# A change to a kernel

A Trainium2 kernel in raw Bass. Each change is traced through the code before it is run; then its result is given, and at the end why.

## The inputs

From the reference program:

~~~python
D_MODEL = 1024
BATCH = 1
SEQ = 512
DEPTH = 2
HEAD_DIM = 64
D_FF = 4 * D_MODEL
RMS_EPS = 1e-6
RWKV_HEADS = 8
RWKV_WIDTH = RWKV_HEADS * HEAD_DIM
RWKV_DECAY_LORA = 64
RWKV_A_LORA = 64
RWKV_GATE_LORA = 128
RWKV_GN_EPS = 6.4e-4
RWKV_SIZES = (RWKV_WIDTH, RWKV_WIDTH, RWKV_WIDTH, RWKV_DECAY_LORA, RWKV_A_LORA, RWKV_GATE_LORA)
RWKV_COLS = sum(RWKV_SIZES)
GDN_HEADS = 8
GDN_WIDTH = GDN_HEADS * HEAD_DIM
GDN_CONV = 4
GDN_CHUNK = 64
GDN_SIZES = (3 * GDN_WIDTH, GDN_HEADS, GDN_HEADS, GDN_WIDTH)
GDN_COLS = sum(GDN_SIZES)
EVEN_COLS = RWKV_COLS + GDN_COLS
EVEN_MIX_WIDTH = RWKV_WIDTH + GDN_WIDTH
DSA_HEADS = 8
DSA_KV_HEADS = 2
DSA_GROUP = DSA_HEADS // DSA_KV_HEADS
DSA_WIDTH = DSA_HEADS * HEAD_DIM
IDX_HEADS = 8
IDX_DIM = 64
DSA_TOPK_MAX = 256
DSA_Q_BLOCK = 128
MOBA_HEADS = 8
MOBA_WIDTH = MOBA_HEADS * HEAD_DIM
MOBA_BLOCK = 256
MOBA_TOPK = 3
MOBA_Q_BLOCK = 32
ODD_COLS = sum(ODD_SIZES)
ODD_MIX_WIDTH = DSA_WIDTH + MOBA_WIDTH
~~~

The reference program's inputs, by name, type and shape:

~~~text
x: float32 [1, 512, 1024]
norm1_g: float32 [2, 1024]
norm2_g: float32 [2, 1024]
mlp_w1: float32 [2, 1024, 4096]
mlp_w2: float32 [2, 4096, 1024]
ev_w_in: float32 [1, 1024, 3856]
ev_w_out: float32 [1, 1024, 1024]
rwkv_mu: float32 [1, 1792]
rwkv_w0: float32 [1, 512]
rwkv_w2: float32 [1, 64, 512]
rwkv_a0: float32 [1, 512]
rwkv_a2: float32 [1, 64, 512]
rwkv_g2: float32 [1, 128, 512]
rwkv_k_k: float32 [1, 512]
rwkv_k_a: float32 [1, 512]
rwkv_r_k: float32 [1, 8, 64]
rwkv_lnx_w: float32 [1, 512]
rwkv_lnx_b: float32 [1, 512]
gdn_conv_w: float32 [1, 4, 1536]
gdn_a_log: float32 [1, 8]
gdn_dt_bias: float32 [1, 8]
gdn_norm_w: float32 [1, 64]
od_w_in: float32 [1, 1024, 2888]
od_w_out: float32 [1, 1024, 1024]
dsa_q_norm: float32 [1, 64]
dsa_k_norm: float32 [1, 64]
idx_k_ln_w: float32 [1, 64]
idx_k_ln_b: float32 [1, 64]
moba_q_norm: float32 [1, 64]
moba_k_norm: float32 [1, 64]
~~~

## The kernel

This version passes the check below. Parts that the changes do not touch are left out, as marked.

~~~python
from contextlib import ExitStack, contextmanager
import numpy as np
import concourse.bass as bass
from concourse import mybir
F32 = mybir.dt.float32
F32R = mybir.dt.float32r
I32 = mybir.dt.int32
ALU = mybir.AluOpType
ACT = mybir.ActivationFunctionType
AX = mybir.AxisListType
P = 128
SEQ = 512
D = 1024
DFF = 4096
HD = 64
KT = D // P
TT = SEQ // P
W = SEQ
NH = 8
PAIRS = NH // 2
# ... lines 21 to 24 left out
UW = 256
USLOT = UW + NH
# ... lines 27 to 33 left out
OD_K, OD_V, OD_IQ, OD_IK, OD_IW = 512, 640, 768, 1280, 1344
OD_MQ = 1352
OD_MV = OD_MQ + 1024
# ... lines 37 to 64 left out
def trunk_kernel(nc, a, out):
    ctx = ExitStack()
    with ctx:
# ... lines 68 to 75 left out
        lower = ctx.enter_context(nc.sbuf_tensor("lower", [P, PARTS], F32))
# ... lines 77 to 82 left out
        AH, AL, HL, HH = (parts(n_, 1, KT, W)[:, 0] for n_ in ("a_hi", "a_lo", "h_lo", "h_hi"))
        WH, WL = parts("w_hi", 2, KT, USLOT), parts("w_lo", 2, KT, USLOT)
# ... lines 85 to 97 left out
        def grid(off, n, w):
            return flat(off, n * w).rearrange("p (n w) -> p n w", n=n)
# ... lines 100 to 103 left out
        HEADS2 = flat(carve(P), P)
# ... lines 105 to 130 left out
        QW = small(2)
# ... lines 132 to 143 left out
        RKV, GQKV = grid(o_rkv, 12, W), grid(o_gqkv, 12, W)
        R, K, V = (grid(o_rkv + i * 4 * W, 4, W) for i in range(3))
        GQ, GK, GV = (grid(o_gqkv + i * 4 * W, 4, W) for i in range(3))
        Z, KK, B, G, BON = (grid(o, 4, W) for o in (o_z, o_kk, o_b, o_g, o_bon))
        CUM = flat(o_cum, 4 * NC * CW).rearrange("p (c k t) -> p c k t", c=4, k=NC)
        tail = top[0]
        XIN = grid(o_gqkv, TT, D)
        PR, PR2 = flat(o_z, P), flat(o_z + P, P)
        SQ = [None] + [grid(o_ring + 4 * W, KT, W)] * 3
# ... lines 153 to 161 left out
        HALVES = (slice(0, HD), slice(HD, P))
        WSLOT = KT * USLOT
# ... lines 164 to 175 left out
        def by_head(x):
            return x.rearrange("p (j q t) -> p j q t", j=PAIRS, q=2)
# ... lines 178 to 182 left out
        EUP, EDN = (home("last", 2 * PAIRS * CW).rearrange("p (j q t) -> p j q t", j=PAIRS, q=2) for _ in range(2))
# ... lines 184 to 186 left out
        RSS, QSS = (RQ[:, :, i * 256:i * 256 + 256].rearrange("p q (j v) -> p j q v", j=PAIRS) for i in range(2))
        SR, SG = (home("odd", PAIRS * HD).rearrange("p (j v) -> p j v", j=PAIRS) for _ in range(2))
# ... lines 189 to 191 left out
        RAW = flat(o_ht, 2 * KT * USLOT).rearrange("p (s k n) -> p s k n", s=2, k=KT)
        SQT = grid(o_ring, 4, W)
        L1 = grid(o_ring, 21, W)
        o_vall = o_ring + 21 * W
        VALL = grid(o_vall, TT, 1024)
        o_score = o_vall + 4096
        SCORE = grid(o_score, 3, W)
        DIST = flat(o_merge, W)
        o_bias = PARTS
        BIASW = P * TT * (TT + 1) // 2
        BIAS = grid(o_bias, 2, BIASW)
        o_att = o_bias + 2 * BIASW
        SQ1, SQK = [grid(o_att, 4, W), grid(o_att + 4 * W, 4, W)], grid(o_att + 9 * W, 2, W)
        RT = grid(o_att, 4, W)
        o_wh1, o_wl1 = PARTS + 4 * KT * W + KT * USLOT, PARTS + 4 * KT * W + 3 * KT * USLOT
        PT = [[grid(o_att, TT, W), grid(o_att + TT * W, TT, W)], [grid(o_wh1, TT, W), grid(o_wl1, TT, W)]]
        assert o_att + (2 * TT + 2) * W <= PARTS + 2 * KT * W
        ZB = [grid(o, 2, W) for o in (o_att + 2 * TT * W, o_ring + 16 * W, o_ring + 18 * W, o_score,
                                      o_score + 2 * W)]
        assert o_score + 4 * W <= PARTS
        NZ = len(ZB)
        OUTT = grid(work, TT, D)
        at = dict(norm1=0, norm2=16, mu=32, w0=46, a0=50, k_k=54, k_a=58, r_k=62, lnx_w=66,
                  lnx_b=70, conv=74)
        NPC = 122
        GDNN, DQN, DKN, LNW, LNB, MQN, MKN = range(7)
        def pc(name, i):
            return PC[:, at[name] + i:at[name] + i + 1]
        def pc2(i):
            return PC2[:, i:i + 1]
        def bias_off(i):
            return P * i * (i + 1) // 2
        bank_filled, bank_read = sem("bank_filled"), sem("bank_read")
# ... lines 225 to 238 left out
        tiles += [(n_, c, o_ + c * P, P) for n_, o_ in (("R", 0), ("V", 1024), ("GQ", GDN_QKV), ("GK", GDN_QKV + 512))
              for c in range(4)]
        tiles += [("GV0", 0, GDN_QKV + 1024, P)] + [("GV1", c, GDN_QKV + 1152 + c * P, P) for c in range(3)]
        tiles += [("Z", c, GDN_Z + c * P, P) for c in range(4)]
# ... lines 243 to 254 stand in the diff
         lo_ready, h1_sq, h1_hi, sq_sum, p_filled, pw_hi, pw_lo, p_hi, p_lo, token_sq, diag_ready) = (sem(n) for n in (
             "dma_gain dma_par dma_late dma_out ident consts squares rms h_ready topk_rounds "
             "pads_zero lora_shifted lora_act conv_out conv_used kk_ready sq_grp rs_grp bonus_in gate_in gate_ln "
             "glog_ready gcum_ready l0_dve l0_act mix_ready h1_ready h_hi h_lo mix_hi mix_lo hi_ready "
             "lo_ready h1_sq h1_hi sq_sum p_filled pw_hi pw_lo p_hi p_lo token_sq diag_ready").split())
        dma_x, p_read = [sem("dma_x0"), sem("dma_x1")], [sem("p_read_dve"), sem("p_read_act")]
        pr_full = [sem("pr_full0"), sem("pr_full1")]
        raw_full = [sem("raw_full0"), sem("raw_full1")]
# ... lines 263 to 276 left out
        (n_sq, n_rs, n_used, ik_centred, dist_ready, idx_acc, idx_masked,
         at_qk, at_z, at_mx, at_p, at_ri, at_n, at_t, at_pt, at_o) = (
             sem(n) for n in (
                 "n_sq n_rs n_used ik_centred dist_ready idx_acc idx_masked "
                 "at_qk at_z at_mx at_p at_ri at_n at_t at_pt at_o").split())
        STEPS = 2 * PAIRS * TT
        LAG = 2
        def rows_of(n):
            return n % TT, slice((n % TT) * P, (n % TT + 1) * P), P * (n % TT + 1)
# ... lines 286 to 294 stand in the diff
        def kmaj(w):
            return w.rearrange("(k p) n -> p k n", p=P)
        @block.sync
        def _(sp):
            def rows(dst, vec):
                sp.dma_start(dst, vec).then_inc(dma_par, 16)
            def parameters():
# ... lines 302 to 310 left out
                for i, name in enumerate(PAR64):
                    rows(PR2[i:i + 1, :].rearrange("p (h d) -> p h d", h=2),
                         a[name].unsqueeze(1).broadcast_to([1, 2, HD]))
                for dst, vec in ((ALOG, a["gdn_a_log"].broadcast_to([P, NH])),
                                 (DTB, a["gdn_dt_bias"].broadcast_to([P, NH])),
# ... lines 316 to 318 left out
            for u, (_, _, col, w) in enumerate(tiles):
                if u >= 2:
                    sp.wait_ge(pw_lo, u - 1)
                sp.dma_start(PRAW[:, u % 2, :, 0:w], kmaj(ev[:, col:col + w])).then_inc(pr_full[u % 2], 16)
# ... lines 323 to 326 left out
            def unit(u, dyn=0):
                if u >= 2:
                    sp.wait_ge(lo_ready, dyn + (u - 1))
            def load_raw(u, cols, at=0):
                sp.dma_start(RAW[:, u % 2, :, at:at + cols.shape[-1]], kmaj(cols))\
                  .then_inc(raw_full[u % 2], 16)
            def w_out(l):
                wout = a["ev_w_out" if l == 0 else "od_w_out"][0]
                for v in range(4):
                    unit(u_out[l] + v)
                    load_raw(u_out[l] + v, wout[:, v * UW:(v + 1) * UW])
            def mlp(l):
                w1, w2 = a["mlp_w1"][l], a["mlp_w2"][l].rearrange("(r p) n -> p r n", p=P)
                with sp.Fori(0, 4) as i:
                    for v in range(8):
                        u = u_mlp[l] + v
                        unit(u, i * 8)
                        if v < 4:
                            load_raw(u, w1[:, bass.ds(i * 1024 + v * UW, UW)])
                        else:
                            sp.dma_start(RAW[:, u % 2, :, 0:UW], w2[:, bass.ds(i * 8, 8), (v - 4) * UW:(v - 3) * UW])\
                              .then_inc(raw_full[u % 2], 16)
            sp.wait_ge(inv_done, 2 * TT)
# ... lines 350 to 368 stand in the diff
                sp.wait_ge(bank_read, q_fin + 2 * i + 2)
                sp.dma_start(out[0, i * P:(i + 1) * P, :], OUTT[:, i, :]).then_inc(dma_out, 16)
            sp.wait_ge(dma_out, 16 * TT)
        @block.tensor
        def _(pe):
            def take(q, dyn=0):
                if q >= 8:
                    pe.wait_ge(bank_read, dyn + (q - 7))
                return bank[q % 8]
            def norm(n):
                o = take(q_norm[n])
                pe.wait_ge(sq_sum, (KT - 1) * n)
                pe.matmul(o[:, :], ONES, SQ[n][:, 0, :], start=True, stop=True).then_inc(bank_filled, 1)
            def products(o, pairs, waits=None):
                n_ = len(pairs)
                for i_, (k, wh, wl, xh, xl) in enumerate(pairs):
                    if waits is not None:
                        waits[0](k)
                    pe.matmul(o, wh, xh, start=(i_ == 0), stop=False)
                    pe.matmul(o, wl, xh, start=False, stop=False)
                for i_, (k, wh, wl, xh, xl) in enumerate(pairs):
                    if waits is not None:
                        waits[1](k)
                    mm = pe.matmul(o, wh, xl, start=False, stop=(i_ == n_ - 1))
                return mm
# ... lines 394 to 397 left out
            def tile(u):
# ... lines 399 to 401 left out
                products(o[0:w, :], [(k, PWH[:, u % 3, k, 0:w], PWL[:, u % 3, k, 0:w], PH[:, k, :], PL[:, k, :])
# ... lines 403 to 416 left out
            def head_sums0(name, squared):
                for c in range(4):
                    pe.matmul(bank_of(pq[name] + c), HEADS2, squared[c], start=True, stop=True).then_inc(p_filled, 1)
# ... lines 420 to 495 left out
            def head_products(s, b, lhs, span, done):
                two = span.rearrange("p (a n) -> p a n", a=2)
                for j in range(PAIRS):
                    for k, first in ((0, 0), (1, 0), (0, 1), (1, 1)):
                        p = k ^ first
                        part = HALVES[p]
                        at = j * W + s * P + k * HD
# ... lines 503 to 658 left out
            pe.wait_ge(bank_read, Q0)
            pe.sem_inc(bank_filled, Q0)
            def split_unit(u, q, xh, xl, dyn_u=0, dyn_q=0, waits=None):
                pe.wait_ge(lo_ready, dyn_u + (u + 1))
                for b in range(2):
                    cols = slice(b * P, (b + 1) * P)
                    products(take(q + b, dyn_q)[:, :],
                             [(k, WH[:, u % 2, k, cols], WL[:, u % 2, k, cols], xh[:, k, :], xl[:, k, :])
                              for k in range(KT)], waits if b == 0 else None).then_inc(bank_filled, 1)
            def normed_split(n):
                return (lambda k: pe.wait_ge(h_hi, KT * (n - 1) + k + 1),
                        lambda k: pe.wait_ge(h_lo, KT * (n - 1) + k + 1))
            def mlp(l):
                def quarter(i, first):
                    for v in range(first, 4):
                        split_unit(u_mlp[l] + v, q_m1[l] + 2 * v, AH, AL, i * 8, i * 16)
                    hidden = (lambda k: pe.wait_ge(h1_hi, i * 8 + (32 * l + k + 1)),
                              lambda k: pe.wait_ge(h1_ready, i * 8 + (32 * l + 4 + k + 1)))
                    for v in range(4):
                        split_unit(u_mlp[l] + 4 + v, q_m2[l] + 2 * v, HH, HL, i * 8, i * 16,
                                   hidden if v == 0 else None)
                n, u = 2 * l + 1, u_mlp[l]
                pe.wait_ge(lo_ready, u + 1)
                sums, tile0, tile1 = take(q_norm[n]), take(q_m1[l]), take(q_m1[l] + 1)
                for k in range(KT):
                    pe.wait_ge(h_hi, KT * (n - 1) + k + 1)
                    for b, o in enumerate((tile0, tile1)):
                        cols = slice(b * P, (b + 1) * P)
                        pe.matmul(o[:, :], WH[:, u % 2, k, cols], AH[:, k, :], start=(k == 0), stop=False)
                        pe.matmul(o[:, :], WL[:, u % 2, k, cols], AH[:, k, :], start=False, stop=False)
                pe.wait_ge(sq_sum, (KT - 1) * n)
                pe.matmul(sums[:, :], ONES, SQ[n][:, 0, :], start=True, stop=True).then_inc(bank_filled, 1)
                for b, o in enumerate((tile0, tile1)):
                    cols = slice(b * P, (b + 1) * P)
                    for k in range(KT):
                        pe.wait_ge(h_lo, KT * (n - 1) + k + 1)
                        mm = pe.matmul(o[:, :], WH[:, u % 2, k, cols], AL[:, k, :], start=False,
                                       stop=(k == KT - 1))
                    mm.then_inc(bank_filled, 1)
# ... lines 698 to 700 left out
            def projected(l, xh, xl, waits):
                for v in range(4):
                    split_unit(u_out[l] + v, q_out[l] + 2 * v, xh, xl, waits=waits if v == 0 else None)
                mlp(l)
# ... lines 705 to 715 stand in the diff
                                    for k in range(KT)])
            for v in range(2):
                o = take(q_v + v)
                for i in range(2):
                    mm = token_major(o[:, i * VIW:(i + 1) * VIW], 2 * v + i, WH[:, u % 2, :, P:USLOT],
                                     WL[:, u % 2, :, P:USLOT])
# ... lines 722 to 770 stand in the diff
                    part = slice(p * HD, (p + 1) * HD)
                    pe.matmul(bank[n % 2 * 2 + p][:, 0:wdt], L1[part, b, rows], L1[part, 8 + b, 0:wdt],
                              start=True, stop=True).then_inc(at_qk, 1)
            def turned(n):
# ... lines 775 to 783 left out
            def values(b):
# ... lines 785 to 787 left out
                for s in range(TT):
                    for p in range(2):
                        mm = pe.matmul(bank[6 + b % 2][p * HD:(p + 1) * HD, s * P:W],
                                       VALL[:, s, b * P + p * HD:b * P + (p + 1) * HD],
                                       PT[b % 2][p][:, s, s * P:W], start=(s == 0), stop=(s == TT - 1),
                                       skip_group_check=True)
# ... lines 794 to 799 stand in the diff
                if n >= LAG:
                    turned(n - LAG)
                    if n - LAG >= TT and (n - LAG) % TT == 0:
                        values((n - LAG) // TT - 1)
            values(2 * PAIRS - 1)
            pe.wait_ge(mix_lo, KT + 2 * PAIRS - 1)
            projected(1, HH, HL, (lambda k: pe.wait_ge(mix_hi, KT + k + 1),
                                  lambda k: pe.wait_ge(mix_lo, KT + k + 1)))
            pe.wait_ge(bank_read, q_fin)
            for i in range(TT):
                for half_ in range(2):
                    o = take(q_fin + 2 * i + half_)
# ... lines 812 to 814 left out
                    mm.then_inc(bank_filled, 1)
        @block.scalar
        def _(act):
            t = Tally(act, act_step)
            def filled(q, dyn=0):
                act.wait_ge(bank_filled, dyn + (q + 1))
            def src(q):
                return bank[q % 8]
            for i, name in enumerate(("norm1_g", "norm2_g")):
# ... lines 824 to 826 left out
            def norm(n, ready, between=lambda k: None):
                for k in range(KT):
                    act.wait_ge(bank_read, ready + k + 1)
                    act.activation(SQ[n][:, k, :], XT[:, k, :], ACT.Square).then_inc(squares, 1)
                    if n % 2 == 1:
                        act.activation(AH[:, k, :], XT[:, k, :], ACT.Copy,
                                       scale=pc("norm2", n // 2 * KT + k)).then_inc(h_hi, 1)
                    between(k)
                filled(q_norm[n])
                act.wait_ge(bank_read, q_norm[n])
                act.activation(RS[n], src(q_norm[n])[:, :], ACT.Ln, bias=RMS_EPS, scale=1.0 / D)\
                   .then_inc(bank_read, 1)
                act.wait_ge(bank_read, q_norm[n] + 1)
                act.activation(RS[n], RS[n], ACT.Exp, scale=-0.5).then_inc(rms, 1)
            def weight_hi(u, dyn=0, q_done=None, dyn_q=0):
                act.wait_ge(raw_full[u % 2], dyn + raw_count(u))
                if q_done is not None:
                    filled(q_done, dyn_q)
                w = unit_cols(u)
                act.activation(WH[:, u % 2, :, 0:w], RAW[:, u % 2, :, 0:w], ACT.Copy).then_inc(hi_ready, 1)
            def h_split(n):
                for k in range(KT):
                    act.wait_ge(h_ready, k + 1)
                    act.activation(HH[:, k, :], SQ[n][:, k, :], ACT.Copy).then_inc(h_hi, 1)
            def tile_hi(u):
# ... lines 852 to 855 left out
                act.activation(PWH[:, u % 3, :, 0:w], PRAW[:, u % 2, :, 0:w], ACT.Copy).then_inc(pw_hi, 1)
# ... lines 857 to 874 left out
            for k in range(KT):
                act.wait_ge(p_filled, pq["x"] + k + 1)
                act.activation(PH[:, k, :], bank[(pq["x"] + k) % 8], ACT.Copy, scale=pc("norm1", k)).then_inc(p_hi, 1)
# ... lines 878 to 890 left out
            for x in range(len(tiles)):
# ... lines 892 to 912 left out
                if x == 7:
                    for c in range(4):
                        q = pq["g"] + c
                        act.wait_ge(p_filled, q + 1)
                        act.activation(G[:, c, :], bank[q % 8], ACT.Copy).then_inc(p_read[1], 1)
# ... lines 918 to 955 left out
            def token_rows(s):
                act.wait_ge(f_vr, s + 1)
                act.activation(flat4(VR[s % 2]), bank[0], ACT.Copy).then_inc(r_vr, 1)
                act.wait_ge(f_vg, s + 1)
                act.activation(flat4(VG[s % 2]), bank[1], ACT.Copy).then_inc(r_vg, 1)
# ... lines 961 to 963 left out
                act.activation(flat4(BTOK[s % 2]), bank[2], ACT.Copy).then_inc(r_btok, 1)
                act.wait_ge(f_ktok, s + 1)
                act.activation(flat4(KTOK[s % 2]), bank[3], ACT.Copy).then_inc(r_ktok, 1)
            def product_of(b, w):
                return ps[:, b:b + 2, :].rearrange("p q (j w t) -> p j q w t", j=PAIRS, w=2)[:, :, :, w, :]
            def lower_rows(s):
                act.wait_ge(f_bd, s + 1)
                act.activation(LTR, product_of(2, 0), ACT.Copy).then_inc(r_lt, 1)
            def key_values(s):
                act.wait_ge(f_mkv, s + 1)
                act.activation(MKV[s], by_head(bank[2]), ACT.Copy).then_inc(r_mkv, 1)
            def solved(s, k):
                c, part = 2 * s + k, HALVES[k]
                act.wait_ge(f_u, c + 1)
                act.activation(flat4(UN)[part, :], ps[part, 6, :], ACT.Copy, scale=-1.0).then_inc(r_u, 1)
                act.wait_ge(f_y, c + 1)
                act.activation(flat4(VN)[part, :], ps[part, 7, :], ACT.Copy).then_inc(r_y, 1)
                act.wait_ge(f_qs, c + 1)
                act.activation(RQ[part, :, :], ps[part, 4:6, :], ACT.Copy).then_inc(r_rs, 1)
            def below_blocks(s, lev):
                for g, xm in enumerate((XMR, XMG)):
                    act.wait_ge(inv_x, 2 * LAST * s + 2 * lev + g + 1)
                    act.activation(flat4(xm), bank[g], ACT.Copy, scale=-1.0).then_inc(inv_xm, 1)
# ... lines 987 to 996 left out
            def turned_out(s):
                rows = slice(s * P, (s + 1) * P)
# ... lines 999 to 1004 left out
                act.activation(GQ[:, :, rows], bank[7].rearrange("p (j t) -> p j t", j=4),
                               ACT.Copy, scale=pc2(GDNN)).then_inc(r_tg, 1)
# ... lines 1007 to 1010 left out
            for s in range(TT + 1):
# ... lines 1012 to 1024 left out
                else:
                    weight_hi(0)
# ... lines 1027 to 1040 left out
            def norm_and_weights(l, n):
                def between(k):
                    if k % 2 == 1:
                        weight_hi(u_out[l] + k // 2 + 2, q_done=q_out[l] + k)
                norm(n, q_out[l], between)
            def mlp(l):
                def quarter(i, units):
                    for v in range(8):
                        if v < 4:
                            for b in (2 * v, 2 * v + 1):
                                sq = SQT[:, b % 4, :]
                                act.wait_ge(bank_read, i * 16 + (q_m1[l] + b + 1))
                                act.activation(sq, sq, ACT.Square).then_inc(h1_sq, 1)
                                act.wait_ge(h1_sq, i * 8 + (32 * l + b + 1))
                                act.activation(HH[:, b, :], sq, ACT.Copy).then_inc(h1_hi, 1)
                        if v < units:
                            weight_hi(u_mlp[l] + 2 + v, i * 64, q_m1[l] + 2 * v + 1, i * 16)
# ... lines 1058 to 1060 left out
            for k in range(KT):
                act.wait_ge(mix_ready, 2 * TT - 1 if k < 4 else 2 * TT)
                act.activation(HH[:, k, :], (R if k < 4 else GQ)[:, k % 4, :], ACT.Copy).then_inc(mix_hi, 1)
            weight_hi(1)
# ... lines 1065 to 1077 stand in the diff
                    vin = src(q_v + v)[:, i * VIW:i * VIW + P].rearrange("p (g d) -> p g d", g=2)
                    act.activation(VALL[:, 2 * v + i, 0:512].rearrange("p (g r d) -> p g r d", g=2, r=4),
                                   vin.unsqueeze(2).broadcast_to([P, 2, 4, HD]), ACT.Copy)
                act.activation(IW[:, 2 * v:2 * v + 2, :],
# ... lines 1082 to 1103 stand in the diff
                    act.activation(x[:, c, :], src(q + c)[:, :], ACT.Ln, bias=RMS_EPS,
# ... lines 1105 to 1144 stand in the diff
                    col = n % 8 * 2 + p
                    act.wait_ge(at_mx, 2 * n + p + 1)
                    z = ZB[n % NZ][:, p, 0:wdt]
                    act.activation(z, z, ACT.Exp, bias=NMX[:, col:col + 1],
                                   accum_out=RSUM[:, col:col + 1]).then_inc(at_p, 1)
            def out_turned(n):
                i, rows, wdt = rows_of(n)
                b = n // TT
                for p in range(2):
                    act.wait_ge(at_t, 2 * n + p + 1)
                    if i == 0 and b >= 2:
                        act.wait_ge(at_o, b - 1)
                    act.activation(PT[b % 2][p][:, 0:i + 1, rows],
                                   bank[4 + p][:, 0:wdt].rearrange("p (s t) -> p s t", t=P),
                                   ACT.Copy).then_inc(at_pt, 1)
            def mixed(b):
                act.wait_ge(at_o, b + 1)
                act.activation(HH[:, b, :], bank[6 + b % 2][:, :], ACT.Copy).then_inc(mix_hi, 1)
# ... lines 1163 to 1170 left out
            mixed(2 * PAIRS - 1)
            weight_hi(u_out[1] + 1)
            norm_and_weights(1, 3)
            mlp(1)
            for i in range(2 * TT):
                filled(q_fin + i)
                act.activation(OUTT[:, i // 2, (i % 2) * 512:(i % 2 + 1) * 512],
                               src(q_fin + i)[:, :], ACT.Copy).then_inc(bank_read, 1)
        @block.vector
        def _(dve):
            t = Tally(dve, dve_step)
            mul, add, sub = ALU.mult, ALU.add, ALU.subtract
            def filled(q, dyn=0):
                dve.wait_ge(bank_filled, dyn + (q + 1))
            def src(q):
                return bank[q % 8]
# ... lines 1187 to 1269 left out
                shifted_tile(R, "R", 0, c, 0)
# ... lines 1271 to 1314 left out
            def gated_inputs():
# ... lines 1316 to 1319 left out
                dve.sem_inc(bank_read, Q0)
            def norm(n):
# ... lines 1322 to 1327 left out
                for k in range(KT):
                    dve.wait_ge(h_hi, KT * (n - 1) + k + 1)
                    dve.tensor_tensor(HL[:, k, :], dst[:, k, :], as_f32(HH[:, k, :]), sub).then_inc(h_lo, 1)
# ... lines 1331 to 1430 left out
            def out_var(s):
# ... lines 1432 to 1437 left out
                dve.tensor_scalar(VAR[:, 0:NH], VAR[:, 0:NH], 1.0 / HD, GN_EPS, mul, add).then_inc(e_var, 1)
            def out_scaled(s):
                dve.wait_ge(e_rstd, s + 1)
                dve.tensor_tensor(heads(OR), heads(OR), per_row(RSTD[:, 0:NH]), mul).then_inc(e_on, 1)
                dve.tensor_tensor(heads(OG), heads(OG), per_row(RSTD[:, NH:2 * NH]), mul).then_inc(e_on, 1)
# ... lines 1443 to 1499 left out
            for k in range(KT):
                dve.wait_ge(mix_hi, k + 1)
                dve.tensor_tensor(HL[:, k, :], (R if k < 4 else GQ)[:, k % 4, :], as_f32(HH[:, k, :]), sub)\
# ... lines 1503 to 1508 left out
            def residual(l):
                n = 2 * l + 1
                for k in range(KT):
                    filled(q_out[l] + k)
                    dve.tensor_tensor(XT[:, k, :], XT[:, k, :], src(q_out[l] + k)[:, :], add).then_inc(bank_read, 1)
# ... lines 1514 to 1518 left out
            def mlp(l):
                dve.wait_ge(rms, 2 * l + 2)
                def relu(i, b):
                    q = q_m1[l] + b
                    filled(q, i * 16)
                    dve.wait_ge(h1_ready, i * 8 + (32 * l + b + 1))
                    dve.scalar_tensor_tensor(out=SQT[:, b % 4, :], in0=src(q)[:, :], scalar=0.0, in1=RS[2 * l + 1],
                                             op0=ALU.max, op1=mul).then_inc(bank_read, 1)
                def hidden_lo(i, b):
                    dve.wait_ge(h1_hi, i * 8 + (32 * l + b + 1))
                    dve.tensor_tensor(HL[:, b, :], SQT[:, b % 4, :], as_f32(HH[:, b, :]), sub).then_inc(h1_ready, 1)
# ... lines 1530 to 1535 left out
                def add_out(i, k):
                    filled(q_m2[l] + k, i * 16)
                    dve.tensor_tensor(XT[:, k, :], XT[:, k, :], src(q_m2[l] + k)[:, :], add)\
                       .then_inc(bank_read, 1)
# ... lines 1540 to 1551 left out
            IK = L1[:, 20, :]
            filled(q_ikm)
            dve.wait_ge(bank_read, q_ikm)
            dve.scalar_tensor_tensor(out=IK, in0=src(q_ikm)[:, :], scalar=-1.0 / HD, in1=IK,
                                     op0=mul, op1=add).then_inc(ik_centred, 1)
            dve.wait_ge(ik_centred, 1)
            dve.sem_inc(bank_read, 1)
            dve.wait_ge(n_rs, 1)
            t.link(dve.scalar_tensor_tensor(out=IK, in0=IK, scalar=pc2(LNW), in1=SQ1[0][:, 0, :],
                                            op0=mul, op1=mul))
            dve.tensor_scalar(IK, IK, pc2(LNB), None, add).then_inc(n_used, 1)
            u = 0
# ... lines 1564 to 1570 stand in the diff
                        dve.tensor_scalar(s, RT[:, u % 4, 0:wdt], wgt, None, mul).then_inc(idx_acc, 1)
                    else:
                        dve.scalar_tensor_tensor(out=s, in0=RT[:, u % 4, 0:wdt], scalar=wgt, in1=s,
                                                 op0=mul, op1=add).then_inc(idx_acc, 1)
# ... lines 1575 to 1579 left out
            with dve.Fori(0, rounds) as r:
                with t.loop(r, 2 * (TT - 1), rounds):
                    for i, sc in enumerate(scores):
# ... lines 1583 to 1585 left out
                    for i, sc in enumerate(scores):
# ... lines 1587 to 1589 left out
            for i in range(TT):
                wdt = P * (i + 1)
                d = DIST[:, W - wdt:W]
                lo = bias_off(i)
                t.step(dve.tensor_copy(BIAS[:, 1, lo:lo + wdt], d))
                if i == 0:
                    t.step(dve.tensor_copy(BIAS[:, 0, lo:lo + wdt], d))
                else:
                    s = SCORE[:, i - 1, 0:wdt]
                    t.link(dve.tensor_scalar(s, s, 0.5 * (CAUSAL_FILL + TAKEN), FAR, ALU.is_gt, mul))
                    t.step(dve.tensor_tensor(BIAS[:, 0, lo:lo + wdt], s, d, ALU.max))
            t.settle()
            dve.wait_ge(n_rs, 2)
            for g in range(2):
                t.step(dve.scalar_tensor_tensor(out=L1[:, 9 + 2 * g, :], in0=L1[:, 8 + 2 * g, :],
                                                scalar=pc2(DKN), in1=SQK[:, g, :], op0=mul, op1=mul))
            t.settle()
# ... lines 1607 to 1617 stand in the diff
                ty, head = b // PAIRS, b % PAIRS * 2 + p
                dve.wait_ge(at_qk, 2 * n + p + 1)
                if n >= NZ:
                    dve.wait_ge(at_t, 2 * (n - NZ) + p + 1)
                dve.scalar_tensor_tensor(out=ZB[n % NZ][:, p, 0:wdt],
                                         in0=BIAS[:, ty, bias_off(i):bias_off(i) + wdt],
                                         scalar=SLOPE[:, ty * NH + head:ty * NH + head + 1],
                                         in1=bank[n % 2 * 2 + p][:, 0:wdt], op0=mul, op1=add)\
                   .then_inc(at_z, 1)
            def top(n, p):
                i, rows, wdt = rows_of(n)
                col = n % 8 * 2 + p
                dve.wait_ge(at_z, 2 * n + p + 1)
                dve.tensor_reduce(NMX[:, col:col + 1], ZB[n % NZ][:, p, 0:wdt], AX.X, ALU.max, negate=True)\
                   .then_inc(at_mx, 1)
            def inverse(n):
                cols = slice(n % 8 * 2, n % 8 * 2 + 2)
                dve.wait_ge(at_p, 2 * n + 2)
                dve.reciprocal(RINV[:, cols], RSUM[:, cols]).then_inc(at_ri, 1)
            def mixed_lo(b):
                dve.wait_ge(mix_hi, KT + b + 1)
# ... lines 1639 to 1644 stand in the diff
                if n >= 1:
                    inverse(n - 1)
                top(n, 1)
                m = n - LAG
# ... lines 1649 to 1651 left out
            mixed_lo(2 * PAIRS - 1)
# ... lines 1653 to 1655 left out
        def _(pool):
            t = Tally(pool, pool_step)
            mul = ALU.mult
            FULL = grid(o_kk, LEVELS, P)
# ... lines 1660 to 1665 left out
            t.step(pool.memset(HEADS2, 0.0))
# ... lines 1667 to 1681 left out
            for p in range(2):
                t.link(pool.memset(HEADS2[p * HD:(p + 1) * HD, p * HD:(p + 1) * HD], 1.0))
# ... lines 1684 to 1698 left out
            for g in range(16):
                col = (g % 2) * NH + g // 2
                t.step(pool.memset(SLOPE[:, col:col + 1], -float(np.float32(2.0) ** np.float32(-0.5 * (g + 1)))))
# ... lines 1702 to 1710 left out
            def of_heads(x):
                return x.unsqueeze(1).unsqueeze(1).broadcast_to([P, PAIRS, 2, HD])
            def gate_rows(s):
                if s > 0:
                    pool.wait_ge(f_grow, s)
                g = GLOG[:, s, :].rearrange("p (j q) -> p j q", q=2).unsqueeze(3).broadcast_to([P, PAIRS, 2, HD])
# ... lines 1717 to 1727 left out
            for s in range(TT):
# ... lines 1729 to 1731 left out
                for g, qi in enumerate((QIG, QIR)):
# ... lines 1733 to 1737 left out
            def weight_lo(u, dyn=0):
                pool.wait_ge(hi_ready, dyn + (u + 1))
                w = unit_cols(u)
                pool.tensor_tensor(WL[:, u % 2, :, 0:w], RAW[:, u % 2, :, 0:w],
                                   as_f32(WH[:, u % 2, :, 0:w]), ALU.subtract)\
                    .then_inc(lo_ready, 1)
            def weights(first, last):
                with pool.Fori(0, (last - first) // 2) as i:
                    weight_lo(first, i * 2)
                    weight_lo(first + 1, i * 2)
            weights(0, 2)
            weights(2, u_kv)
            t.link(pool.iota(DIST.bitcast(I32), [[-1, W]], base=W - P, channel_multiplier=1))
# ... lines 1751 to 1765 stand in the diff
                pool.wait_ge(at_ri, n + 1)
                for p in range(2):
                    col = n % 8 * 2 + p
                    z = ZB[n % NZ][:, p, 0:wdt]
                    pool.tensor_scalar(z, z, RINV[:, col:col + 1], None, mul).then_inc(at_n, 1)
            weight_lo(u_out[1] + 1)
            weights(u_out[1] + 2, u_mlp[1] + 32)
# ... lines 1773 to 1793 left out
~~~

## The check

Each version is built for the chip and then run in the instruction-level simulator with its race detector on. The run must end, and the outputs must be finite and agree with the reference within bounds. A version can fail by a data race, a semaphore race, a deadlock, NaN or inf, wrong values, a read of memory that it has not written, or a refusal by the build. The simulator fills memory that was never written with NaN and refuses most reads of bytes that still belong to an earlier tile. The race detector takes semaphore waits and drains, with what follows from them, as order. Queue order serves between TensorE's matmuls and transposes, except in the row-tile case below; on another engine it does not order a compute instruction's write after an earlier compute instruction's read, whatever the distance. It also counts as data races, when nothing orders them, two engines on one PSUM bank and 32-partition quadrant, reads included; two matmuls from different row tiles of one tiling mode into one bank and quadrant; and two Pool instructions in which different Q7 cores both read or both write the same 16 partitions, the cores being counted from each operand's start partition. A wait on an engine's compute instruction covers its earlier compute instructions. Most reads of SBUF or PSUM bytes last written under another tensor's name are refused, padding included.

## Change 1, to the kernel above

~~~diff
--- before.py
+++ after.py
@@ -243,12 +243,14 @@
         tile_q = [pq[n_] + c for n_, c, _, _ in tiles]
         q_out, q_m1, q_m2 = [71, 214], [80, 223], [88, 231]
         q_norm = [None, 79, 144, 222]
-        q_k, q_ik, q_v, q_iq, q_ikm, q_ikv, q_mv = 145, 147, 148, 150, 154, 159, [155, 160]
-        q_idx, q_dq, q_k2n, q_mq, q_dqn, q_mk, q_mqn, q_mkn = (
-            164, 188, 192, 194, 198, 202, 206, 210)
+        q_ik, q_v, q_iq, q_ikm, q_k, q_ikv = 145, 146, 148, 152, 153, 155
+        q_mv = [156, 157, 158, 159, 206, 207, 212, 213]
+        q_idx, q_dq = [160 + u + u // NH for u in range(3 * NH)], [168, 177, 186, 187]
+        q_k2n, q_mq, q_dqn, q_mk, q_mqn, q_mkn = 188, [190, 191, 196, 197], 192, [198, 199, 204, 205], 200, 208
         q_fin = 287
         VIW = P + NH
-        u_out, u_mlp, u_kv, u_iq, u_mv, u_dq, u_mqk = [0, 48], [4, 52], 36, 38, 40, 42, 44
+        u_out, u_mlp = [0, 48], [4, 52]
+        u_ikv, u_iq, u_kv, u_mv, u_dq, u_mq, u_mk = 36, 37, 39, [40, 47], 41, 43, 45
         (dma_gain, dma_par, dma_late, dma_out, ident, consts, squares, rms, h_ready, topk_rounds,
          pads_zero, lora_shifted, lora_act, conv_out, conv_used, kk_ready, sq_grp, rs_grp, bonus_in, gate_in, gate_ln,
          glog_ready, gcum_ready, l0_dve, l0_act, mix_ready, h1_ready, h_hi, h_lo, mix_hi, mix_lo, hi_ready,
@@ -286,9 +288,9 @@
         block = ctx.enter_context(nc.Block())
         ev, od = a["ev_w_in"][0], a["od_w_in"][0]
         def raw_count(u):
-            return 16 * (u // 2 + 1) + (48 if u >= u_kv else 0)
+            return 16 * (u // 2 + 1) + (48 if u >= (u_ikv, u_kv)[u % 2] else 0)
         def unit_cols(u):
-            return USLOT if u == u_kv + 1 else UW
+            return USLOT if u == u_ikv else UW
         def as_f32(x):
             return x.bitcast(F32)
         x_rows = a["x"][0].rearrange("(t p) d -> p t d", p=P)
@@ -350,19 +352,25 @@
             sp.wait_ge(f_mkv, TT)
             w_out(0)
             mlp(0)
+            unit(u_ikv)
+            for half in range(2):
+                load_raw(u_ikv, od[:, OD_IK:OD_IK + HD], at=half * HD)
+            load_raw(u_ikv, od[:, OD_V:OD_V + 128], at=128)
+            load_raw(u_ikv, od[:, OD_IW:OD_IW + NH], at=UW)
+            def columns(u, col):
+                unit(u)
+                load_raw(u, od[:, col:col + UW])
+            for v in range(2):
+                columns(u_iq + v, OD_IQ + v * UW)
             unit(u_kv)
             for g in range(2):
                 for half in range(2):
                     load_raw(u_kv, od[:, OD_K + g * HD:OD_K + (g + 1) * HD], at=(2 * g + half) * HD)
-            unit(u_kv + 1)
-            for half in range(2):
-                load_raw(u_kv + 1, od[:, OD_IK:OD_IK + HD], at=half * HD)
-            load_raw(u_kv + 1, od[:, OD_V:OD_V + 128], at=128)
-            load_raw(u_kv + 1, od[:, OD_IW:OD_IW + NH], at=UW)
-            for u0, col in ((u_iq, OD_IQ), (u_mv, OD_MV), (u_dq, 0), (u_mqk, OD_MQ), (u_mqk + 2, OD_MQ + 512)):
+            columns(u_mv[0], OD_MV)
+            for u0, col in ((u_dq, 0), (u_mq, OD_MQ), (u_mk, OD_MQ + 512)):
                 for v in range(2):
-                    unit(u0 + v)
-                    load_raw(u0 + v, od[:, col + v * UW:col + (v + 1) * UW])
+                    columns(u0 + v, col + v * UW)
+            columns(u_mv[1], OD_MV + UW)
             w_out(1)
             mlp(1)
             for i in range(TT):
@@ -705,11 +713,10 @@
             projected(0, HH, HL, (lambda k: pe.wait_ge(mix_hi, k + 1),
                                   lambda k: pe.wait_ge(mix_lo, k + 1)))
             norm(2)
-            split_unit(u_kv, q_k, HH, HL, waits=normed_split(2))
-            u = u_kv + 1
+            u = u_ikv
             pe.wait_ge(lo_ready, u + 1)
             products(take(q_ik)[:, :], [(k, WH[:, u % 2, k, 0:P], WL[:, u % 2, k, 0:P], HH[:, k, :],
-                                         HL[:, k, :]) for k in range(KT)]).then_inc(bank_filled, 1)
+                                         HL[:, k, :]) for k in range(KT)], normed_split(2)).then_inc(bank_filled, 1)
             def token_major(o, i, wh, wl):
                 rows = slice(i * P, (i + 1) * P)
                 return products(o, [(k, HH[:, k, rows], HL[:, k, rows], wh[:, k, :], wl[:, k, :])
@@ -722,49 +729,59 @@
                 mm.then_inc(bank_filled, 1)
             for v in range(2):
                 split_unit(u_iq + v, q_iq + 2 * v, HH, HL)
-            def mv(v):
-                u = u_mv + v
+            def unit_tile(u, b, q):
+                cols = slice(b * P, (b + 1) * P)
                 pe.wait_ge(lo_ready, u + 1)
-                for i in range(TT):
-                    token_major(take(q_mv[v] + i)[:, 0:UW], i, WH[:, u % 2, :, 0:UW],
+                products(take(q)[:, :], [(k, WH[:, u % 2, k, cols], WL[:, u % 2, k, cols], HH[:, k, :], HL[:, k, :])
+                                         for k in range(KT)]).then_inc(bank_filled, 1)
+            def mv(v, tiles_):
+                u = u_mv[v]
+                pe.wait_ge(lo_ready, u + 1)
+                for i in tiles_:
+                    token_major(take(q_mv[v * TT + i])[:, 0:UW], i, WH[:, u % 2, :, 0:UW],
                                 WL[:, u % 2, :, 0:UW])\
                         .then_inc(bank_filled, 1)
-            pe.wait_ge(bank_read, q_ik + 1)
-            pe.matmul(take(q_ikm)[:, :], HEADS2, L1[:, 20, :], start=True, stop=True).then_inc(bank_filled, 1)
-            mv(0)
-            pe.wait_ge(n_sq, 1)
-            pe.matmul(take(q_ikv)[:, :], HEADS2, SQ1[0][:, 0, :], start=True, stop=True).then_inc(bank_filled, 1)
-            mv(1)
-            pe.wait_ge(n_used, 1)
-            u = 0
-            for i in range(1, TT):
+            def index_products(i):
                 for hh in range(NH):
                     p, j = hh % 2, hh // 2
-                    pe.matmul(take(q_idx + u)[:, 0:P * (i + 1)],
+                    pe.matmul(take(q_idx[(i - 1) * NH + hh])[:, 0:P * (i + 1)],
                               L1[p * HD:(p + 1) * HD, 16 + j, i * P:(i + 1) * P],
                               L1[p * HD:(p + 1) * HD, 20, 0:P * (i + 1)],
                               start=True, stop=True).then_inc(bank_filled, 1)
-                    u += 1
+            pe.wait_ge(bank_read, q_ik + 1)
+            pe.matmul(take(q_ikm)[:, :], HEADS2, L1[:, 20, :], start=True, stop=True).then_inc(bank_filled, 1)
+            split_unit(u_kv, q_k, HH, HL)
+            pe.wait_ge(n_sq, 1)
+            pe.matmul(take(q_ikv)[:, :], HEADS2, SQ1[0][:, 0, :], start=True, stop=True).then_inc(bank_filled, 1)
+            mv(0, range(TT))
+            pe.wait_ge(n_used, 1)
+            for i in range(1, TT):
+                index_products(i)
+                if i < TT - 1:
+                    unit_tile(u_dq, i - 1, q_dq[i - 1])
             def head_sums(n, q, x):
                 pe.wait_ge(n_sq, n)
                 for t in range(x.shape[1]):
                     pe.matmul(take(q + t)[:, :], HEADS2, x[:, t, :], start=True, stop=True)\
                         .then_inc(bank_filled, 1)
-            for v in range(2):
-                split_unit(u_dq + v, q_dq + 2 * v, HH, HL)
+            split_unit(u_dq + 1, q_dq[2], HH, HL)
             head_sums(2, q_k2n, SQK)
-            for v in range(2):
-                split_unit(u_mqk + v, q_mq + 2 * v, HH, HL)
+            split_unit(u_mq, q_mq[0], HH, HL)
             head_sums(3, q_dqn, SQ1[0])
-            for v in range(2):
-                split_unit(u_mqk + 2 + v, q_mk + 2 * v, HH, HL)
+            split_unit(u_mq + 1, q_mq[2], HH, HL)
+            split_unit(u_mk, q_mk[0], HH, HL)
             head_sums(4, q_mqn, SQ1[1])
+            split_unit(u_mk + 1, q_mk[2], HH, HL)
+            mv(1, range(0, 2))
             head_sums(5, q_mkn, SQ1[0])
-            pe.wait_ge(n_used, 5)
-            pe.wait_ge(bank_read, q_out[1])
+            mv(1, range(2, TT))
+            pe.wait_ge(n_used, 3)
+            pe.wait_ge(bank_read, q_mkn + 4)
             def scores(n):
                 i, rows, wdt = rows_of(n)
                 b = n // TT
+                if n == PAIRS * TT:
+                    pe.wait_ge(n_used, 5)
                 for p in range(2):
                     if n >= 2:
                         pe.wait_ge(at_z, 2 * (n - 2) + p + 1)
@@ -794,6 +811,7 @@
                 mm.then_inc(at_o, 1)
             scores(0)
             scores(1)
+            pe.wait_ge(bank_read, q_out[1])
             for n in range(STEPS + LAG):
                 if n + 2 < STEPS:
                     scores(n + 2)
@@ -1065,13 +1083,12 @@
             norm_and_weights(0, 1)
             mlp(0)
             norm(2, q_norm[2] - 8,
-                 lambda k: weight_hi(u_kv + (k - 5) // 2, q_done=q_norm[2] - 8 + k) if k in (5, 7) else None)
+                 lambda k: weight_hi(u_ikv + (k - 5) // 2, q_done=q_norm[2] - 8 + k) if k in (5, 7) else None)
             h_split(2)
-            for q, tile in ((q_k, 8), (q_k + 1, 10), (q_ik, 20)):
+            def evacuate(q, tile):
                 filled(q)
                 act.activation(L1[:, tile, :], src(q)[:, :], ACT.Copy).then_inc(bank_read, 1)
-                if q == q_k + 1:
-                    weight_hi(u_iq, q_done=q)
+            evacuate(q_ik, 20)
             for v in range(2):
                 filled(q_v + v)
                 for i in range(2):
@@ -1082,22 +1099,21 @@
                                src(q_v + v)[:, 0:2 * VIW].rearrange("p (i c) -> p i c", i=2)[:, :, P:VIW],
                                ACT.Copy, scale=float(NH) ** -0.5).then_inc(bank_read, 1)
             weight_hi(u_iq + 1, q_done=q_v + 1)
-            def evacuate(q, tile):
-                filled(q)
-                act.activation(L1[:, tile, :], src(q)[:, :], ACT.Copy).then_inc(bank_read, 1)
             for v in range(2):
                 for b in range(2):
                     evacuate(q_iq + 2 * v + b, 16 + 2 * v + b)
-                weight_hi(u_mv + v, q_done=q_iq + 2 * v + 1)
+                weight_hi(u_iq + 2 + v, q_done=q_iq + 2 * v + 1)
             act.wait_ge(ik_centred, 1)
             act.activation(SQ1[0][:, 0, :], L1[:, 20, :], ACT.Square).then_inc(n_sq, 1)
-            def mv(v):
-                act.wait_ge(bank_read, q_mv[v])
-                for i in range(TT):
-                    filled(q_mv[v] + i)
+            act.wait_ge(bank_read, q_k)
+            for b in range(2):
+                evacuate(q_k + b, 8 + 2 * b)
+            def mv(v, tiles_):
+                for i in tiles_:
+                    q = q_mv[v * TT + i]
+                    filled(q)
                     act.activation(VALL[:, i, 512 + v * UW:512 + (v + 1) * UW],
-                                   src(q_mv[v] + i)[:, 0:UW], ACT.Copy).then_inc(bank_read, 1)
-                weight_hi(u_dq + v, q_done=q_mv[v] + 3)
+                                   src(q)[:, 0:UW], ACT.Copy).then_inc(bank_read, 1)
             def inverse_rms(q, x):
                 for c in range(x.shape[1]):
                     filled(q + c)
@@ -1105,40 +1121,49 @@
                                    scale=1.0 / HD).then_inc(bank_read, 1)
                 act.wait_ge(bank_read, q + x.shape[1])
                 act.activation(x, x, ACT.Exp, scale=-0.5).then_inc(n_rs, 1)
-            mv(0)
             inverse_rms(q_ikv, SQ1[0][:, 0:1, :])
-            mv(1)
+            weight_hi(u_dq, q_done=q_k + 1)
+            mv(0, range(TT))
+            weight_hi(u_dq + 1, q_done=q_mv[TT - 1])
             u = 0
             for i in range(1, TT):
                 for hh in range(NH):
-                    filled(q_idx + u)
+                    filled(q_idx[u])
                     if u >= 4:
                         act.wait_ge(idx_acc, u - 3)
-                    act.activation(RT[:, u % 4, 0:P * (i + 1)], src(q_idx + u)[:, 0:P * (i + 1)],
+                    act.activation(RT[:, u % 4, 0:P * (i + 1)], src(q_idx[u])[:, 0:P * (i + 1)],
                                    ACT.Relu, scale=float(HD) ** -0.5).then_inc(bank_read, 1)
                     u += 1
+                if i < TT - 1:
+                    evacuate(q_dq[i - 1], i - 1)
+            weight_hi(u_mq, q_done=q_dq[1])
+            act.wait_ge(bank_read, q_k + 2)
             act.activation(SQK, L1[:, 8:12:2, :], ACT.Square).then_inc(n_sq, 1)
-            def project(u0, q0, tile):
-                for v in range(2):
-                    for b in range(2):
-                        evacuate(q0 + 2 * v + b, tile + 2 * v + b)
-                    if u0 + 2 + v != u_out[1] + 1:
-                        weight_hi(u0 + 2 + v, q_done=q0 + 2 * v + 1)
+            def project(u, qs, tile):
+                for b in range(2):
+                    evacuate(qs[b], tile + b)
+                if u + 2 <= u_mv[1]:
+                    weight_hi(u + 2, q_done=qs[1])
             def squares_of(x, q_last, sq):
                 act.wait_ge(bank_read, q_last + 1)
                 act.activation(sq, x, ACT.Square).then_inc(n_sq, 1)
-            project(u_dq, q_dq, 0)
+            project(u_dq + 1, q_dq[2:], 2)
             act.wait_ge(idx_acc, u)
-            squares_of(L1[:, 0:4, :], q_dq + 3, SQ1[0])
+            squares_of(L1[:, 0:4, :], q_dq[3], SQ1[0])
             inverse_rms(q_k2n, SQK)
-            project(u_mqk, q_mq, 4)
-            squares_of(L1[:, 4:8, :], q_mq + 3, SQ1[1])
+            project(u_mq, q_mq[:2], 4)
             inverse_rms(q_dqn, SQ1[0])
-            project(u_mqk + 2, q_mk, 12)
+            project(u_mq + 1, q_mq[2:], 6)
+            squares_of(L1[:, 4:8, :], q_mq[3], SQ1[1])
+            project(u_mk, q_mk[:2], 12)
+            inverse_rms(q_mqn, SQ1[1])
+            project(u_mk + 1, q_mk[2:], 14)
             act.wait_ge(n_used, 3)
-            squares_of(L1[:, 12:16, :], q_mk + 3, SQ1[0])
-            inverse_rms(q_mqn, SQ1[1])
+            squares_of(L1[:, 12:16, :], q_mk[3], SQ1[0])
+            mv(1, range(0, 2))
             inverse_rms(q_mkn, SQ1[0])
+            mv(1, range(2, TT))
+            weight_hi(u_out[1], q_done=q_mk[3])
             def probs(n):
                 i, rows, wdt = rows_of(n)
                 for p in range(2):
@@ -1564,7 +1589,7 @@
             for i in range(1, TT):
                 for hh in range(NH):
                     wdt = P * (i + 1)
-                    dve.wait_ge(bank_read, q_idx + u + 1)
+                    dve.wait_ge(bank_read, q_idx[u] + 1)
                     wgt = IW[:, i, hh:hh + 1]
                     s = SCORE[:, i - 1, 0:wdt]
                     if hh == 0:
@@ -1607,11 +1632,12 @@
             for g in range(2):
                 ins = dve.tensor_copy(L1[:, 8 + 2 * g, :], L1[:, 9 + 2 * g, :])
             ins.then_inc(n_used, 1)
-            for n, (lo, wgt, rs) in enumerate(((0, QW[:, 0:1], SQ1[0]), (4, QW[:, 1:2], SQ1[1]),
-                                               (12, pc2(MKN), SQ1[0]))):
-                dve.wait_ge(n_rs, n + 3)
+            def normed_heads(n, lo, wgt, rs):
+                dve.wait_ge(n_rs, n)
                 dve.scalar_tensor_tensor(out=wide(L1[:, lo:lo + 4, :]), in0=wide(L1[:, lo:lo + 4, :]),
                                          scalar=wgt, in1=wide(rs), op0=mul, op1=mul).then_inc(n_used, 1)
+            for n in range(2):
+                normed_heads(n + 3, 4 * n, QW[:, n:n + 1], SQ1[n])
             def score(n, p):
                 i, rows, wdt = rows_of(n)
                 b = n // TT
@@ -1639,6 +1665,8 @@
                 dve.tensor_tensor(HL[:, b, :], bank[6 + b % 2][:, :], as_f32(HH[:, b, :]), sub)\
                    .then_inc(mix_lo, 1)
             for n in range(STEPS):
+                if n == 3:
+                    normed_heads(5, 12, pc2(MKN), SQ1[0])
                 score(n, 0)
                 score(n, 1)
                 top(n, 0)
@@ -1751,15 +1779,13 @@
             t.link(pool.tensor_copy(DIST, DIST.bitcast(I32)))
             pool.affine_select(out=DIST, in_=DIST, pattern=[[-1, W]], compare_op=ALU.is_ge, fill=FAR,
                                base=W - P, channel_multiplier=1).then_inc(dist_ready, 1)
-            weight_lo(u_kv)
-            weight_lo(u_kv + 1)
-            weights(u_kv + 2, u_mqk)
+            weights(u_ikv, u_ikv + 8)
             for i in range(1, TT):
                 pool.wait_ge(idx_acc, NH * i)
                 d = SCORE[:, i - 1, P * i:P * (i + 1)]
                 pool.affine_select(out=d, in_=d, pattern=[[-1, P]], compare_op=ALU.is_ge,
                                    fill=CAUSAL_FILL, base=0, channel_multiplier=1).then_inc(idx_masked, 1)
-            weights(u_mqk, u_out[1])
+            weights(u_ikv + 8, u_out[1])
             weight_lo(u_out[1])
             for n in range(STEPS):
                 i, rows, wdt = rows_of(n)
~~~

### Trace

1. The hunks in order.
   - Numbering: new q numbers for banks `q % 8`; units become ikv 36, iq 37-38, kv 39, mv 40 and 47, dq 41-42, mq 43-44, mk 45-46.
   - `raw_count`/`unit_cols`: expected `raw_full` values; the 264-column unit is now 36, in slot 0.
   - SP: load order of RAW.
   - PE: ik product first, `unit_tile` between index rounds, mv(1) split in two, attention entered on `n_used` 3 and `bank_read` 212, with later waits for 5 and 214.
   - ACT: evacuation order into L1 and VALL, `weight_hi` positions, squares and inverse rms in SQ1/SQK.
   - DVE: `q_idx[u]`; the mk normalisation moves to attention step 3.
   - Pool: `weights(36, 44)`, then `weights(44, 48)`.

2. Are the q numbers in issue order on PE? ik 145, v 146-147, iq 148-151, ikm 152, k 153-154, ikv 155, mv 156-159. `q_idx` gives 160-167, 169-176, 178-185, with dq 168 and 177 between and 186-187 after. Then k2n 188-189, mq 190-191, dqn 192-195, mq 196-197, mk 198-199, mqn 200-203, mk 204-205, mv 206-207, mkn 208-211, mv 212-213, `q_out` 214. PE issues exactly this order and there is no gap.

3. Does ACT read in the same order? It reads 145-151; DVE waits `bank_read` 152 and raises it to 153; ACT waits `bank_read, q_k` = 153. After that, ACT alone reads 153 to 213 in number order. `take(q)` waits q-7, so each bank is read before refill. This closes.

4. Do the raw counts hold? Unit 36 has four DMAs: 16*19+48 = 352, against 18*16+64 = 352. Unit 37 has one: 304 = 19*16. Unit 39 has four: 16*20+48 = 368 = 304+64. Unit 47: 16*24+48 = 432, also 23 single loads and one of 64. The waits ask for full sums, as the Trainium skill's DMA page requires.

5. Does a WH slot get overwritten early? `weight_hi(38)` waits filled 147, the last use of 36. 39 waits 149, 40 waits 151, 41 waits 154, 42 waits 159, 43 waits 177, 44 waits 187, 45 waits 191, 46 waits 197, 47 waits 199, 48 waits 205. Each is the last product of the unit two earlier. The order of `hi_ready` is 36 to 48 without a break.

6. Pool's loop body is traced with `unit_cols(36)` = 264 for even units. Units 38, 40, 42 therefore also read RAW and WH columns 256:264 of slot 0. Were they written? Unit 36 wrote both, and later slot loads write only 0:256. The extra WL columns are rewritten after `hi_ready` 39, which follows filled 147, the last read of them. The access is harmless.

7. Can the queues block? Pool waits for hi of 43, which ACT gives after the index loop. That loop needs only DVE's `idx_acc` and PE; `unit_tile(u_dq)` needs lo of 41, already given, and dq+1 needs lo of 42. ACT waits `n_used` 3 before the mk squares; DVE reaches it with `n_rs` 3, which comes from dqn earlier on ACT. DVE at step 3 waits `n_rs` 5, which ACT gives before `probs`. No cycle is seen in the printed lines.

8. Early attention banks: `scores(0)` and `scores(1)` write banks 0-3. mkn 208-211 used those banks, and `pe.wait_ge(bank_read, q_mkn + 4)` = 212 means they are read. 212 and 213 use banks 4 and 5, which `turned` touches only after the wait for 214. Operands for b < 4 are L1 0-3 and 8-11, covered by `n_used` 3. At n = 16 the wait for 5 covers 4-7 and 12-15.

9. What lies under the buffers that stay live longer? `SQ1[0]` is `o_att` to `o_att + 4W`. `PT[0][0]` is `grid(o_att, TT, W)`: the same bytes. `SQ1[1]` equals `PT[0][1]`, but its reader finishes before DVE's `score(0, 0)` and is covered by any `at_z` wait. The mk rms values in `SQ1[0]` are now read by `normed_heads(5, 12, pc2(MKN), SQ1[0])` at DVE step n = 3, inside the attention loop. Formerly PE waited `n_used` 5 before any score, which put every PT write after that read.

10. Is the first PT write ordered after that read? `out_turned(0)` writes `PT[0][0][:, 0:1, 0:128]`, part of tile 0 of `SQ1[0]`, after `at_t` 1. PE issues `turned(0)` at its n = 2, just after `scores(4)`. That waits `at_z` 2*2+p+1 = 5 and 6, DVE's `score(2, 0)` and `score(2, 1)`. The probabilities of step 0 need `at_ri` 1, given by DVE's `inverse(0)` in step 1. So PE can transpose step 0 when DVE has only finished the scores of step 2. DVE still has `top(2, 0)`, `inverse(1)`, `top(2, 1)` before step 3 and `normed_heads`.

11. Does a later wait close it? The `at_z` values that imply the mk read are 7 and up; PE waits for them in `scores(5)`, after `turned(0)`. The wait for `n_used` 5 stands at n = 16. In `out_turned(0)` the printed waits are only `at_t`; the `at_o` wait needs b >= 2. What remains is ACT's own position: `probs(2)` waits `at_mx` 5 and 6, still DVE step 2; `probs(3)` would wait 7 and 8, after the read. The loop placing `probs` against `out_turned` is left out, as is the body of `turned`. PE uses `n - LAG` with LAG = 2 and DVE has `m = n - LAG`. If ACT keeps that lag, `out_turned(0)` follows `probs(2)` and nothing orders it with the DVE read. Only a lag of three on ACT, or a hidden wait, would close it.

12. Other overlays: ZB[0] covers part of SQK, whose DVE reads precede `n_used` 3, and the first score waits for PE's `at_qk`, issued after it. PT[1] lies on slot 1 of WH and WL; unit 47 is finished before `bank_read` 214. HH[b] is rewritten after `at_o`, after mv(1) on PE. These close.

13. Weighing: numbering, counts, slots and queues close. The exposed access is the DVE read of `SQ1[0]` at step 3 against ACT's write of `PT[0][0]` for step 0. The printed waits reach only DVE step 2. The forecast is a data race there, with the unprinted ACT loop as the remaining doubt.

Verdict before the run: it fails with a data race (chance of passing: 30 in 100).

### Result

The version failed with a data race.

~~~text
RaceCondition: Single-core race (core 0)
READ(lower) without proper synchronization with prior op WRITE(lower) that updates raw_full0 to 368, but this READ only waited on raw_full0 >= 352. The prior op is SDMA packets on HWDGE queue of SP (qSPDynamicHW) engines 0,1,2,3,4,5,6,7,8,9,10,11,12,13,14,15 (#94 on engine 0).
Prior Instruction I-223 :  SP DMACopy wait:S[lo_ready]>=37 out=[dt.float32@lower_set+6696:[[28224, 128], [264, 8], [1, 256]]] in=[dt.float32@in_od_w_in_dram_set+1024:[[2888, 128], [369664, 8], [1, 256]]] queue=qSPDynamicHW mode=Copy oob_is_err=True cce_op=AluOpType.bypass single_packet=False ant_dge_precooked=True  update:S[raw_full0]+=16
Current Instruction I-11390 :  PL TensorTensor wait:S[hi_ready]>=R[Pool_tmp_11387] out=[dt.float32r@w_lo_set:[[4224, 128], [1, 2112]]] in=[dt.float32@lower_set+6696:[[28224, 128], [1, 2112]], dt.float32@w_hi_set:[[4224, 128], [1, 2112]]] op=AluOpType.subtract  update:S[lo_ready]++1
~~~

## Trying a fix

The message names Pool's subtract over 2112 = 8 x 264 elements of RAW slot 0, so unit 36's body, and SP's load of unit 38 (offset 1024 = `OD_IQ` + 256), which raises `raw_full0` from 352 to 368. The change moved `u_kv` from 36 to 39 but left Pool's `weights(2, u_kv)`. Its trip count, (39 - 2) // 2 = 18 instead of 17, now takes units 2 to 37. That raises `lo_ready` to 37 and frees slot 0 for unit 38. Then `weights(u_ikv, u_ikv + 8)` takes unit 36 again: its wait for `hi_ready` 37 implies only `raw_full0` 352, while SP overwrites the slot. Every later `lo_ready` count is two early. The first loop must end at 36, the new first unit, so its bound has to be `u_ikv`.

~~~diff
--- before.py
+++ after.py
@@ -1775,5 +1775,5 @@
                     weight_lo(first + 1, i * 2)
             weights(0, 2)
-            weights(2, u_kv)
+            weights(2, u_ikv)
             t.link(pool.iota(DIST.bitcast(I32), [[-1, W]], base=W - P, channel_multiplier=1))
             t.link(pool.tensor_copy(DIST, DIST.bitcast(I32)))
~~~

The loop makes 17 trips, units 2 to 35, and the next starts at 36, so each unit raises `lo_ready` once. Unit 38's load then waits for the 264-column subtract of unit 36, and Pool's unit 38 waits for `hi_ready` 39, behind `raw_full0` 368. The risk is the read of `SQ1[0]` at DVE step 3 against the first write of `PT[0][0]`, trace steps 9 to 11, which the left-out ACT loop decides. Chance of passing: 64 in 100.

The patched version failed with a data race.

~~~text
RaceCondition: Single-core race (core 0)
WRITE(upper) without proper synchronization with prior op READ(upper) which is DVE instruction #738, but this WRITE is only synchronized with DVE instructions through #737.
Prior Instruction I-10567 : DVE TensorScalarPtr wait:S[n_rs]>=5 out=[dt.float32@lower_set+17064:[[28224, 128], [1, 2048]]] in=[dt.float32@lower_set+17064:[[28224, 128], [1, 2048]], dt.float32@lower_set+6030:[[28224, 128], [1, 1]], dt.float32@upper_set+2560:[[24776, 128], [1, 2048]]] op0=AluOpType.mult reverse0=False op1=AluOpType.mult reverse1=False apply_transpose=False is_tensor_scalar_addr=False is_scalar_tensor_tensor=True is_tensor_tensor_scan=False negate_second_output=False  update:S[n_used]++1
[cut]
~~~

### A second try, on top of the first

The first fault is gone; a second one that it hid now shows, the one trace steps 9 to 11 found. DVE #738 is `normed_heads(5, 12, pc2(MKN), SQ1[0])`: it waits `n_rs` 5 and reads `upper` from 2560, which is `o_att` - PARTS = 2 * BIASW, 2048 elements. `PT[0][0]` has the same bytes. The message is cut before the writer, which is likely ACT's `out_turned(0)`. Its chain is `at_t`, `turned(0)`, `scores(4)`, `at_z` 6: DVE step 2. The read stands at step 3, set by the change's `if n == 3:`, and the write is ordered only through #737. It is enough that the read precede an `at_z` that `scores(4)` waits for. At step 2 it stands before `score(2, 0)`, so `at_z` 5 covers it.

~~~diff
--- before.py
+++ after.py
@@ -1666,5 +1666,5 @@
                    .then_inc(mix_lo, 1)
             for n in range(STEPS):
-                if n == 3:
+                if n == 2:
                     normed_heads(5, 12, pc2(MKN), SQ1[0])
                 score(n, 0)
~~~

PE waits for `at_z` 5 and 6 before `turned(0)`, so every write of `PT[0][0]` follows the read. The wait for `n_rs` 5 cannot block: ACT raises it before `probs`, from `mkn` sums that PE issues before `scores(0)`. Counts of `n_used` and `at_z` keep their order, and L1 12 to 15 is used by PE only from n = 16 on, after `n_used` 5. A further hidden fault in the left-out lines is the remaining risk. Chance of passing: 86 in 100.

The patched version passed the check.

The run confirms that the check passes with both edits, though not on a chip. It cures the second fault: `normed_heads` now precedes the `at_z` that `scores(4)` waits for. DVE's wait for `n_rs` 5 comes one step earlier but adds no order: `score(2, 0)` waits for `at_qk` 5, which PE raises after its wait for `bank_read` 214, and ACT raises that count after `n_rs` 5. That every PT write follows rests on the left-out body of `turned`, which must raise `at_t`; the wait for it in `out_turned` is printed. The writer is cut from the message, so `out_turned(0)` is an inference. The chain that the second try gave, through `at_z` 6, reaches only `score(2, 1)`; order through #737, the instruction just before the read, fits `top(2, 1)`, whose `at_mx` 6 `probs(2)` waits for, as step 11 expected. No other printed line needs the same mend.

## Why change 1 failed

Pool must split each weight unit once, because SP and PE read `lo_ready` as a count of units. Before the change `u_kv` was the first odd-layer unit as well as the K unit, so one name bounded the earlier loop rightly. The change parted the two meanings and kept the name that moved.

The second rule: a buffer that shares bytes with a later one and was last read by a compute instruction may be overwritten by another compute instruction only when a wait or a drain, or what follows from them, orders the write after that read. PE's wait for `n_used` 5 before any score gave that to `SQ1[0]`; the change put that wait at n = 16 and the read into step 3.

A chip would be harmed too: the DMA can replace the bytes being read, and `lo_ready` running two ahead releases RAW loads and matmuls early.

The trace in hindsight. The forecast of a data race was right, but the first run reported another fault than the one it rested on. Step 6's "The access is harmless" holds for the extra columns in the trips for units 38, 40 and 42, but it passed over the same loop's first trip. Step 13's "numbering, counts, slots and queues close" is false for the counts and the slots. Step 5's "the last use of 36" is false for the same reason: Pool's second pass read unit 36's WH slot again, and `filled` 147 did not cover that read. Step 1 omitted the unchanged `weights(2, u_kv)`, whose bound moved.

Steps 9 to 11 found a real fault: the run of the first try reported the read of `SQ1[0]`, so neither a longer lag on ACT nor a hidden wait closes it. Steps 10 and 11 rested in part on left-out ACT and PE lines, and step 11 said so. The patched version moves that read to step 2, before an `at_z` that step 10 had already named.

To carry over. When a change renumbers units, search unchanged lines for every use of the moved constants and recount the loop trips and semaphore total they give, checking that each unit is handled once and at no less than its own width. When it moves a read later, check that the first write to the same bytes still waits for it.
